# Two-bank wide projection blocks for the output projections, the MLP and the odd mixer, with a new PSUM split and an earlier GLA decay

A Trainium2 kernel in Tile, reviewed for correctness before it was run.

## The reference

~~~python
import jax, jax.numpy as jnp
from jax import lax
import numpy as np
D_MODEL = 2048
BATCH = 1
SEQ = 256
DEPTH = 2
CHUNK = 64
EPS = 1e-6
MIX_HALF = D_MODEL // 2
CONV_WIDTH = 3
CONV_DIM = MIX_HALF
ATT_HEADS = 8
ATT_HEAD_DIM = MIX_HALF // ATT_HEADS
ATT_PAST_CHUNKS = 8
ATT_BAND = (ATT_PAST_CHUNKS + 1) * CHUNK
REL_CLIP = 256
REL_TABLE = (CHUNK - 1) + REL_CLIP + 1
HGRN_HEADS = 8
HGRN_EXPAND = 128
HGRN_DK_TOTAL = HGRN_HEADS * HGRN_EXPAND
HGRN_DV_TOTAL = MIX_HALF
HGRN_DV = HGRN_DV_TOTAL // HGRN_HEADS
GLA_HEADS = 4
GLA_DV_TOTAL = MIX_HALF
GLA_DK_TOTAL = GLA_DV_TOTAL // 2
GLA_DK = GLA_DK_TOTAL // GLA_HEADS
GLA_DV = GLA_DV_TOTAL // GLA_HEADS
GLA_GATE_RANK = 16
GLA_GATE_NORMALIZER = 16.0
EVEN_SIZES = (CONV_DIM, CONV_DIM, CONV_DIM, MIX_HALF, MIX_HALF, MIX_HALF)
ODD_SIZES = (HGRN_DK_TOTAL, HGRN_DK_TOTAL, HGRN_DV_TOTAL, HGRN_DV_TOTAL,
             GLA_DK_TOTAL, GLA_DK_TOTAL, GLA_DV_TOTAL, GLA_DV_TOTAL, GLA_GATE_RANK)
EVEN_IN = 3 * CONV_DIM + 3 * MIX_HALF
ODD_IN = 2 * HGRN_DK_TOTAL + 2 * HGRN_DV_TOTAL + 2 * GLA_DK_TOTAL + 2 * GLA_DV_TOTAL + GLA_GATE_RANK
D_FF = 4 * D_MODEL
N_EVEN = (DEPTH + 1) // 2
N_ODD = DEPTH // 2
kernel_name = "hybrid_conv_chunkattn_hgrn2_gla_block"
def rmsnorm(x, g):
    x32 = x.astype(jnp.float32)
    y = x32 * lax.rsqrt(jnp.mean(x32 * x32, axis=-1, keepdims=True) + EPS)
    return (y * g.astype(jnp.float32)).astype(x.dtype)
def split_cols(t, sizes):
    idx = [int(v) for v in np.cumsum(sizes)[:-1]]
    return jnp.split(t, idx, axis=-1)
def short_conv_mixer(b_gate, c_gate, h, conv_w):
    u = c_gate * h
    s = u.shape[1]
    up = jnp.pad(u, ((0, 0), (CONV_WIDTH - 1, 0), (0, 0)))
    y = conv_w[0] * up[:, 0:s]
    for j in range(1, CONV_WIDTH):
        y = y + conv_w[j] * up[:, j:j + s]
    return b_gate * y
def chunked_band_attention(q, k, v, rel_bias):
    b, s, h, dh = q.shape
    nc = s // CHUNK
    pad = ((0, 0), (ATT_PAST_CHUNKS * CHUNK, 0), (0, 0), (0, 0))
    kp = jnp.pad(k, pad).reshape(b, nc + ATT_PAST_CHUNKS, CHUNK, h, dh)
    vp = jnp.pad(v, pad).reshape(b, nc + ATT_PAST_CHUNKS, CHUNK, h, dh)
    k_band = jnp.concatenate([kp[:, j:j + nc] for j in range(ATT_PAST_CHUNKS + 1)], axis=2)
    v_band = jnp.concatenate([vp[:, j:j + nc] for j in range(ATT_PAST_CHUNKS + 1)], axis=2)
    qc = q.reshape(b, nc, CHUNK, h, dh)
    scores = jnp.einsum('bnqhd,bnkhd->bhnqk', qc, k_band).astype(jnp.float32) * (dh ** -0.5)
    qi = np.arange(CHUNK)[:, None]
    ki = np.arange(ATT_BAND)[None, :]
    rel = ATT_PAST_CHUNKS * CHUNK + qi - ki
    idx = np.clip(rel, -(CHUNK - 1), REL_CLIP) + (CHUNK - 1)
    bias = rel_bias[:, idx].astype(jnp.float32)
    valid = (np.arange(nc)[:, None] + ki // CHUNK) >= ATT_PAST_CHUNKS
    scores = scores + bias[None, :, None]
    scores = jnp.where(valid[None, None, :, None, :], scores, -1e30)
    p = jax.nn.softmax(scores, axis=-1).astype(v.dtype)
    o = jnp.einsum('bhnqk,bnkhd->bnqhd', p, v_band)
    return o.reshape(b, s, h * dh)
def chunk_gated_recurrence(q, k, v, log_a):
    out_dtype = v.dtype
    b, s, h, dk = q.shape
    dv = v.shape[-1]
    nc = s // CHUNK
    def to_chunks(t):
        return t.astype(jnp.float32).reshape(b, nc, CHUNK, h, t.shape[-1]).transpose(1, 0, 3, 2, 4)
    qc, kc, vc = to_chunks(q), to_chunks(k), to_chunks(v)
    bc = jnp.cumsum(to_chunks(log_a), axis=3)
    causal = np.tril(np.ones((CHUNK, CHUNK), dtype=bool))[:, :, None]
    def step(state, inp):
        q_, k_, v_, b_ = inp
        diff = b_[:, :, :, None, :] - b_[:, :, None, :, :]
        decay = jnp.exp(jnp.where(causal, diff, -jnp.inf))
        scores = jnp.einsum('bhtd,bhsd,bhtsd->bhts', q_, k_, decay)
        o = jnp.einsum('bhts,bhse->bhte', scores, v_) + jnp.einsum('bhtd,bhde->bhte', q_ * jnp.exp(b_), state)
        b_last = b_[:, :, -1:, :]
        state = jnp.exp(b_last[:, :, 0, :])[..., None] * state + jnp.einsum('bhsd,bhse->bhde', k_ * jnp.exp(b_last - b_), v_)
        return state, o
    s0 = jnp.zeros((b, h, dk, dv), jnp.float32)
    _, o = lax.scan(step, s0, (qc, kc, vc, bc))
    return o.transpose(1, 0, 3, 2, 4).reshape(b, s, h, dv).astype(out_dtype)
def hgrn2_mixer(q_raw, f_raw, i_raw, g_raw, lb, norm_g):
    b, s, _ = q_raw.shape
    q = jax.nn.silu(q_raw).reshape(b, s, HGRN_HEADS, HGRN_EXPAND)
    f = lb + (1.0 - lb) * jax.nn.sigmoid(f_raw.astype(jnp.float32))
    log_f = jnp.log(f).reshape(b, s, HGRN_HEADS, HGRN_EXPAND)
    k = (1.0 - f).reshape(b, s, HGRN_HEADS, HGRN_EXPAND)
    i = i_raw.reshape(b, s, HGRN_HEADS, HGRN_DV)
    o = chunk_gated_recurrence(q, k, i, log_f)
    o = rmsnorm(o, norm_g.reshape(HGRN_HEADS, HGRN_DV)).reshape(b, s, HGRN_DV_TOTAL)
    return o * jax.nn.silu(g_raw)
def gla_mixer(q_raw, k_raw, v_raw, r_raw, a_lr, wa2, ba, norm_g):
    b, s, _ = q_raw.shape
    q = q_raw.reshape(b, s, GLA_HEADS, GLA_DK) * (GLA_DK ** -0.5)
    k = k_raw.reshape(b, s, GLA_HEADS, GLA_DK)
    v = v_raw.reshape(b, s, GLA_HEADS, GLA_DV)
    log_a = jax.nn.log_sigmoid((a_lr @ wa2 + ba).astype(jnp.float32)) / GLA_GATE_NORMALIZER
    o = chunk_gated_recurrence(q, k, v, log_a.reshape(b, s, GLA_HEADS, GLA_DK))
    o = rmsnorm(o, norm_g.reshape(GLA_HEADS, GLA_DV)).reshape(b, s, GLA_DV_TOTAL)
    return o * jax.nn.silu(r_raw)
def setup_inputs(seed: int = 0) -> dict:
    key = jax.random.key(seed)
    ks = jax.random.split(key, 16)
    f32 = jnp.float32
    nrm = lambda k, shape, sc: jax.random.normal(k, shape, f32) * sc
    return {
        "x": nrm(ks[0], (BATCH, SEQ, D_MODEL), 1.0),
        "norm_g": 1.0 + nrm(ks[1], (DEPTH, 4, D_MODEL), 0.02),
        "even_w_in": nrm(ks[2], (N_EVEN, D_MODEL, EVEN_IN), D_MODEL ** -0.5),
        "even_conv_w": nrm(ks[3], (N_EVEN, CONV_WIDTH, CONV_DIM), CONV_WIDTH ** -0.5),
        "even_rel_bias": nrm(ks[4], (N_EVEN, ATT_HEADS, REL_TABLE), 0.1),
        "even_w_out": nrm(ks[5], (N_EVEN, D_MODEL, D_MODEL), D_MODEL ** -0.5),
        "odd_w_in": nrm(ks[6], (N_ODD, D_MODEL, ODD_IN), D_MODEL ** -0.5),
        "hgrn_lb": nrm(ks[7], (DEPTH, HGRN_DK_TOTAL), 0.5),
        "hgrn_norm_g": 1.0 + nrm(ks[8], (N_ODD, HGRN_DV_TOTAL), 0.02),
        "gla_wa2": nrm(ks[9], (N_ODD, GLA_GATE_RANK, GLA_DK_TOTAL), GLA_GATE_RANK ** -0.5),
        "gla_ba": nrm(ks[10], (N_ODD, GLA_DK_TOTAL), 0.01),
        "gla_norm_g": 1.0 + nrm(ks[11], (N_ODD, GLA_DV_TOTAL), 0.02),
        "odd_w_out": nrm(ks[12], (N_ODD, D_MODEL, D_MODEL), D_MODEL ** -0.5),
        "mlp_w1": nrm(ks[13], (DEPTH, D_MODEL, D_FF), D_MODEL ** -0.5),
        "mlp_w2": nrm(ks[14], (DEPTH, D_FF, D_MODEL), D_FF ** -0.5),
    }
def reference(x, norm_g, even_w_in, even_conv_w, even_rel_bias, even_w_out,
              odd_w_in, hgrn_lb, hgrn_norm_g, gla_wa2, gla_ba, gla_norm_g, odd_w_out,
              mlp_w1, mlp_w2):
    b, s, _ = x.shape
    lb_soft = jax.nn.softmax(hgrn_lb.astype(jnp.float32), axis=0)
    lb_all = jnp.cumsum(lb_soft, axis=0) - lb_soft[0]
    h = x
    for l in range(DEPTH):
        g = norm_g[l]
        u = rmsnorm(h, g[0])
        if l % 2 == 0:
            e = l // 2
            proj = u @ even_w_in[e]
            b_gate, c_gate, hc, q, k, v = split_cols(proj, EVEN_SIZES)
            ya = short_conv_mixer(b_gate, c_gate, hc, even_conv_w[e])
            shp = (b, s, ATT_HEADS, ATT_HEAD_DIM)
            yb = chunked_band_attention(q.reshape(shp), k.reshape(shp), v.reshape(shp), even_rel_bias[e])
            y = jnp.concatenate([ya, yb], axis=-1) @ even_w_out[e]
        else:
            o_i = l // 2
            proj = u @ odd_w_in[o_i]
            hq, hf, hi, hg, gq, gk, gv, gr, ga = split_cols(proj, ODD_SIZES)
            yc = hgrn2_mixer(hq, hf, hi, hg, lb_all[l], hgrn_norm_g[o_i])
            yd = gla_mixer(gq, gk, gv, gr, ga, gla_wa2[o_i], gla_ba[o_i], gla_norm_g[o_i])
            y = jnp.concatenate([yc, yd], axis=-1) @ odd_w_out[o_i]
        h = h + rmsnorm(y, g[1])
        u = rmsnorm(h, g[2])
        z = jnp.square(jax.nn.relu(u @ mlp_w1[l])) @ mlp_w2[l]
        h = h + rmsnorm(z, g[3])
    return h
_drawn_inputs = setup_inputs
def setup_inputs(seed=0):
    import zlib
    import numpy as np
    out = dict(_drawn_inputs(seed))
    spreads = {}
    factors = {'even_rel_bias': 4.119, 'hgrn_norm_g': 64.0, 'gla_ba': 32.349, 'gla_norm_g': 62.97}
    for name, (base, spread) in spreads.items():
        noise = np.random.default_rng([zlib.crc32(name.encode()), seed]).standard_normal(out[name].shape)
        drawn = base * np.exp(spread * noise) if base else spread * noise
        out[name] = __import__('jax').numpy.asarray(drawn.astype(out[name].dtype))
    for name, factor in factors.items():
        out[name] = (out[name] * factor).astype(out[name].dtype)
    return out
~~~

## The kernel before

This version passed the check below.

Parts that the change does not touch are left out, as marked.

~~~python
from contextlib import ExitStack
import numpy as np
import concourse.bacc as bacc
import concourse.bass as bass
import concourse.tile as tile
from concourse import mybir
from concourse._compat import with_exitstack
from concourse.bass_utils import run_bass_kernel_spmd
F32 = mybir.dt.float32
F32R = mybir.dt.float32r
AF = mybir.ActivationFunctionType
ALU = mybir.AluOpType
AX = mybir.AxisListType
PSUM = bass.MemoryType.PSUM
P = 128
D = 2048
KT = D // P
EPS = 1e-6
NT = 2
SLAB = 2
RAW_BUFS = 3
W_BUFS = 8
LEAD = 6
X_BUFS = 1
ACC_BUFS = 3
AUX_BUFS = 5
TAIL = 4
LEVELS = (1, 2, 4, 8, 16, 32, 64)
NL = len(LEVELS)
LN_MAX = 2.0 ** 62
RATE = 0.4
WARM = 8
@with_exitstack
def trunk(ctx, tc, x, norm_g, e_win, rbf, e_wout, o_win, lbraw, smalls, wa2, ba, o_wout, w1, w2,
          c_ident, c_flip, c_mask, out):
    nc = tc.nc
    const = ctx.enter_context(tc.tile_pool(name="const", bufs=1))
    xtp = ctx.enter_context(tc.tile_pool(name="xtp", bufs=4))
    x2p = ctx.enter_context(tc.tile_pool(name="x2p", bufs=8))
    rawp = ctx.enter_context(tc.tile_pool(name="rawp", bufs=RAW_BUFS))
    wp = ctx.enter_context(tc.tile_pool(name="wp", bufs=W_BUFS))
    st = ctx.enter_context(tc.tile_pool(name="st", bufs=4))
    dram = ctx.enter_context(tc.tile_pool(name="dram", bufs=1, space=bass.MemoryType.DRAM))
    accp = ctx.enter_context(tc.tile_pool(name="accp", bufs=ACC_BUFS, space=PSUM))
    auxp = ctx.enter_context(tc.tile_pool(name="auxp", bufs=AUX_BUFS, space=PSUM))
    def aux():
        return auxp.tile([P, 512], F32, name="aux")
    nc.scalar.preload_act_table_set("natural_log_exp_and_others")
    ident = const.tile([P, P], F32, name="ident")
    nc.scalar.dma_start(out=ident, in_=c_ident)
    ng_rows = const.tile([P, P], F32, name="ng_rows")
    nc.gpsimd.dma_start(out=ng_rows, in_=norm_g.rearrange("l i (kt p) -> (l i kt) p", p=P))
    flip = const.tile([P, P], F32R, name="flip")
    sm_rows = const.tile([40, P], F32, name="sm_rows")
    ng_t = const.tile([P, P], F32, name="ng_t")
    sm_t = const.tile([P, 40], F32, name="sm_t")
    epst = const.tile([P, 1], F32, name="epst")
    nc.vector.memset(epst, EPS)
    def load_norms():
        ps = aux()
        nc.tensor.transpose(out=ps[:, 0:P], in_=ng_rows, identity=ident)
        nc.vector.tensor_copy(out=ng_t, in_=ps[:, 0:P])
    def load_smalls():
        nc.gpsimd.dma_start(out=flip, in_=c_flip)
        nc.gpsimd.dma_start(out=sm_rows, in_=smalls)
        ps = aux()
        nc.tensor.transpose(out=ps[:, 0:40], in_=sm_rows, identity=ident[0:40, 0:40])
        nc.vector.tensor_copy(out=sm_t, in_=ps[:, 0:40])
    lbd = dram.tile([2, 8, P], F32, name="lbd")
    def raw_tile():
        return rawp.tile([P, SLAB, 512], F32, name="raw")
    def prep_gla(pool):
        gcat = pool.tile([P, 16 * 32 + 96], F32R, name="gcat")
        wab = pool.tile([33, 512], F32, name="wab")
# ... lines 75 to 103 left out
    def rsqrt_of(ss, n, inv, base=None):
        a, b, c, d = base or (inv, -0.5 * inv, epst, -0.5 * EPS)
        hv = st.tile([P, n], F32, name="rs_v", bufs=4)
        nc.vector.tensor_scalar(out=hv, in0=ss, scalar1=b, scalar2=d, op0=ALU.mult, op1=ALU.add)
        r = st.tile([P, n], F32, name="rs_r", bufs=4)
        nc.scalar.activation(out=r, in_=ss, func=AF.Ln, scale=a, bias=c)
        nc.scalar.activation(out=r, in_=r, func=AF.Exp, scale=-0.5)
        a = st.tile([P, n], F32, name="rs_a", bufs=4)
# ... lines 112 to 116 left out
        o = st.tile([P, n], F32, name="rs_o", bufs=12)
        nc.vector.scalar_tensor_tensor(out=o, in0=a, scalar=1.5, in1=r, op0=ALU.add, op1=ALU.mult)
        return o
    def powers(r):
        r2 = st.tile([P, 1], F32, name="pw2")
        nc.vector.tensor_tensor(out=r2, in0=r, in1=r, op=ALU.mult)
        a, b = [st.tile([P, 1], F32, name="pw4" + n) for n in "ab"]
# ... lines 124 to 126 left out
    def base_of(ss, pre):
        t = total(ss)
        c, d = [st.tile([P, 1], F32, name="base" + n) for n in "cd"]
# ... lines 130 to 132 left out
    def total(ss):
        t = st.tile([P, 1], F32, name="rs_t")
        nc.vector.tensor_reduce(out=t, in_=ss, axis=AX.X, op=ALU.add)
        return t
    def pair(pool, tag, a, n):
        o = pool.tile([P, 2, a, n], F32R, name=tag)
        return o[:, 0], o[:, 1]
    def split4(pool, tag, ps, g=None, dst=None):
        hi, lo = dst or pair(pool, tag, 4, P)
        psv = ps.rearrange("p (k n) -> p k n", k=4)
        if g is None:
            nc.scalar.copy(out=hi, in_=psv)
            nc.vector.tensor_tensor(out=lo, in0=psv, in1=hi, op=ALU.subtract)
        else:
            for k in range(4):
                nc.scalar.activation(out=hi[:, k, :], in_=psv[:, k, :], func=AF.Copy, scale=g[:, k:k + 1])
            for k in range(4):
                nc.vector.scalar_tensor_tensor(out=lo[:, k, :], in0=psv[:, k, :], scalar=g[:, k:k + 1],
                                               in1=hi[:, k, :], op0=ALU.mult, op1=ALU.subtract)
        return hi, lo
    def transpose4(src, pool=auxp, name="aux"):
        ps = pool.tile([P, 512], F32, name=name)
        for k in range(4):
            nc.tensor.transpose(out=ps[:, k * P:(k + 1) * P], in_=src[:, k * P:(k + 1) * P], identity=ident)
        return ps
    class XT:
        def __init__(self):
            self.g = {}
        def put(self, t, kg, pair):
            self.g[(t, kg)] = pair
        def get(self, t, kt):
            hi, lo = self.g[(t, kt // 4)]
            return hi[:, kt % 4, :], lo[:, kt % 4, :]
    class XIn(XT):
        def __init__(self):
            super().__init__()
            self.full = {}
        def dst(self, t, kg):
            if kg not in self.full:
                self.full[kg] = xtp.tile([P, 4, 2, NT * P], F32R, name="xt")
            return [self.full[kg][:, :, i, t * P:(t + 1) * P] for i in range(2)]
        def both(self, kt):
            return self.full[kt // 4][:, kt % 4, :, :]
    class Block:
        def __init__(self, wv, n0, n, kts, lhs, evac):
            self.wv, self.n0, self.n, self.kts, self.lhs, self.evac = wv, n0, n, kts, lhs, evac
            self.ps = {}
            self.w = {}
            self.nslab = len(kts) // SLAB
        def load(self, s, extra=None):
            k0 = self.kts[s * SLAB]
            raw = rawp.tile([P, SLAB, 512], F32, name="raw")
            nc.sync.dma_start(out=raw[:, :, 0:self.n], in_=self.wv[:, k0:k0 + SLAB, self.n0:self.n0 + self.n])
            pool, tag, bufs = (wp, "w", W_BUFS) if extra is None else (extra, "x", X_BUFS)
            hi = pool.tile([P, SLAB, 512], F32R, name=tag + "hi", bufs=bufs)
            lo = pool.tile([P, SLAB, 512], F32R, name=tag + "lo", bufs=bufs)
            nc.scalar.copy(out=hi[:, :, 0:self.n], in_=raw[:, :, 0:self.n])
            nc.vector.tensor_tensor(out=lo[:, :, 0:self.n], in0=raw[:, :, 0:self.n], in1=hi[:, :, 0:self.n],
                                    op=ALU.subtract)
            self.w[s] = (hi, lo)
        def mm(self, s, t):
            if s == 0:
                self.ps[t] = accp.tile([P, 512], F32, name="acc")
            ps = self.ps[t][:, 0:self.n]
            hi, lo = self.w[s]
            for i in range(SLAB):
                xh, xl = self.lhs(t, self.kts[s * SLAB + i])
                first = s == 0 and i == 0
                last = s == self.nslab - 1 and i == SLAB - 1
                nc.tensor.matmul(ps, xh, hi[:, i, 0:self.n], start=first, stop=False)
                nc.tensor.matmul(ps, xh, lo[:, i, 0:self.n], start=False, stop=False)
                nc.tensor.matmul(ps, xl, hi[:, i, 0:self.n], start=False, stop=last)
            if s == self.nslab - 1:
                self.evac(t, self.ps.pop(t))
    class Hid(XT):
        def put2(self, kt, hi, lo):
            for i in range(2):
                self.g[kt + i] = (hi[:, i, :], lo[:, i, :])
        def get(self, t, kt):
            if kt in self.g:
                return [a[:, t * P:(t + 1) * P] for a in self.g[kt]]
            return super().get(t, kt)
    class UpBlock(Block):
        def __init__(self, wv, n0, n, kts, lhs, evac, banks=None):
            super().__init__(wv, n0, n, kts, lhs, evac)
            self.banks = banks or (lambda: [aux() for _ in range(4)])
        def mm(self, s, t):
            if t == 0:
                return
            if s == 0:
                self.ps = self.banks()
            hi, lo = self.w[s]
            for j in range(4):
                cs = slice(j * P, (j + 1) * P)
                for i in range(SLAB):
                    x = self.lhs(self.kts[s * SLAB + i])
                    first = s == 0 and i == 0
                    last = s == self.nslab - 1 and i == SLAB - 1
                    nc.tensor.matmul(self.ps[j], hi[:, i, cs], x, start=first, stop=False)
                    nc.tensor.matmul(self.ps[j][:, 0:NT * P], lo[:, i, cs], x[:, 0, :], start=False, stop=last)
                if s == self.nslab - 1:
                    self.evac(j, self.ps[j])
    def banks():
        return [accp.tile([P, 512], F32, name="acc") if j % 2 == 0 else aux() for j in range(4)]
    bg = []
    credit = [0.0]
    def step():
        if bg:
            try:
                next(bg[0])
            except StopIteration:
                bg.pop(0)
                step()
    soon = []
    def later(f, slabs=2):
        soon.append([slabs, f])
    def tick(n=1):
        due = []
        for e in list(soon):
            e[0] -= n
            if e[0] <= 0:
                soon.remove(e)
                due.append(e[1])
        for f in due:
            f()
    def drain():
        while soon:
            tick(99)
        while bg:
            step()
    def run(blocks, tail=0, between=None, extra=None, rate=0.0, hooks={}, lead=None):
        items = [(b, s) for b in blocks for s in range(b.nslab)]
        n = len(items) - tail
        n0 = 0
        if lead is not None:
            n0 = LEAD
            for i, (b, s) in enumerate(items[:n0]):
                b.load(s)
                for f in hooks.get(i, ()):
                    f()
                b.mm(s, 0)
            lead()
            for b, s in items[:n0]:
                b.mm(s, 1)
        for i, (b, s) in enumerate(items[n0:n], n0):
            b.load(s)
            for f in hooks.get(i, ()):
# ... lines 280 to 287 left out
        for t in range(NT):
# ... lines 289 to 292 left out
            if between is not None and t == 0:
                between(0)
    def wview(w):
        return w.rearrange("(kt p) n -> p kt n", p=P)
    ALLK = list(range(KT))
    def sumsq_of(src, jpool):
        ss = st.tile([P, 4], F32, name="ss4")
        for i in range(4):
            junk = jpool.tile([P, 512], F32, name="junk", bufs=1)
# ... lines 302 to 304 left out
    def prenorm_r(hh, jpool):
        return rsqrt_of(total(sumsq_of(hh, jpool)), 1, 1.0 / D)
    def prenorm(t, hh, l, i, X, jpool):
        prenorm_x(t, hh, l, i, X)
        return prenorm_r(hh, jpool)
    def prenorm_x(t, hh, l, i, X, kgs=range(4)):
        g = gcol(l, i)
        for kg in kgs:
            X.put(t, kg, split4(None, None, transpose4(hh[:, kg * 512:(kg + 1) * 512]), g[:, kg * 4:kg * 4 + 4],
                                X.dst(t, kg)))
    def add_post(t, y, r, h):
        for i in range(4):
            c = slice(i * 512, (i + 1) * 512)
            nc.vector.scalar_tensor_tensor(out=h[t][:, c], in0=y[t][:, c], scalar=r, in1=h[t][:, c],
                                           op0=ALU.mult, op1=ALU.add)
    def gbc_tile(pool, l, i):
        t = pool.tile([P, D], F32, name="gbc", bufs=1)
        def load(c):
            def f():
                cs = slice(c * 1024, (c + 1) * 1024)
                nc.sync.dma_start(out=t[:, cs], in_=norm_g[l, i, cs].partition_broadcast(P))
            return f
        return t, [load(0), load(1)]
    def out_proj(l, w, kts, X2, y, h, X, ypool, reload=()):
        gbc, gl = gbc_tile(ypool, l, 1)
        hooks = {2: gl[0:1], 5: gl[1:2]}
        for i, f in enumerate(reload):
            hooks[9 + 2 * i] = [f]
        ss = [st.tile([P, 4], F32, name="ssy") for _ in range(NT)]
        rst = {}
        def mk(nb):
            def evac(t, ps):
                c = slice(nb * 512, (nb + 1) * 512)
                junk = ypool.tile([P, 512], F32, name="junk", bufs=1)
                nc.scalar.activation(out=junk, in_=ps, func=AF.Square, accum_out=ss[t][:, nb:nb + 1])
                nc.vector.tensor_tensor(out=y[t][:, c], in0=ps, in1=gbc[:, c], op=ALU.mult)
            return evac
        def between(t):
            add_post(t, y, rsqrt_of(total(ss[t]), 1, 1.0 / D), h)
            rst[t] = prenorm(t, h[t], l, 2, X, ypool)
        run([Block(wview(w), nb * 512, 512, kts if nb == 0 else ALLK, X2.get, mk(nb)) for nb in range(4)],
            tail=TAIL, between=between, extra=ypool, hooks=hooks)
        return rst, lambda: between(1)
    def mlp(l, X, rst, y, ypool, between, lead):
        gbc, gl = gbc_tile(ypool, l, 3)
        hid = {}
        w1v, w2v = wview(w1[l]), wview(w2[l])
        ss = [st.tile([P, 4], F32, name="ssy") for _ in range(NT)]
        sl = [st.tile([P, 1], F32, name="ssl") for _ in range(NT)]
        NCH = 8
        pre, base = {}, {}
        def finish(t):
            between(t, rsqrt_of(sl[t], 1, None, base[t]))
        def lead_in():
            lead()
            for t in range(NT):
                pre[t] = powers(rst[t])
        def up(c):
            def mk(j):
                def evac(t, ps):
                    r = ypool.tile([P, 512], F32, name="relu", bufs=2)
                    nc.scalar.activation(out=r, in_=ps, func=AF.Relu)
                    r2 = ypool.tile([P, 512], F32, name="ulo", bufs=2)
                    nc.vector.tensor_tensor(out=r2, in0=r, in1=r, op=ALU.mult)
                    later(lambda: hid[c].put(t, c * 2 + j, split4(x2p, "x2", transpose4(r2, accp, "acc"))))
                return evac
            def mk_up(j):
                st2 = {}
                def evac(i, ps):
                    a = ypool.tile([P, 256], F32, name="ulo", bufs=2)
                    nc.scalar.copy(out=a, in_=ps[:, 256:512])
                    if i % 2 == 0:
                        st2["z"] = ypool.tile([P, 2, 256], F32, name="relu", bufs=2)
                    z = st2["z"]
                    nc.vector.tensor_tensor(out=z[:, i % 2, :], in0=ps[:, 0:256], in1=a, op=ALU.add)
                    if i % 2:
                        r2 = ypool.tile([P, 2, 256], F32, name="relu2", bufs=1)
                        nc.vector.scalar_tensor_tensor(out=r2, in0=z, scalar=0.0, in1=z, op0=ALU.max, op1=ALU.mult)
                        hi, lo = pair(x2p, "x2", 2, 256)
                        nc.scalar.copy(out=hi, in_=r2)
                        nc.vector.tensor_tensor(out=lo, in0=r2, in1=hi, op=ALU.subtract)
                        hid[c].put2(c * 8 + j * 4 + i - 1, hi, lo)
                return evac
            hid[c] = Hid()
            return [Block(w1v, (c * 2 + j) * 512, 512, ALLK, X.get, mk(j)) if c == 0 and j == 0 else
                    UpBlock(w1v, (c * 2 + j) * 512, 512, ALLK, X.both, mk_up(j)) for j in range(2)]
        def down(c):
            def mk(nb):
                def evac(t, ps):
                    cs = slice(nb * 512, (nb + 1) * 512)
                    if c == 0:
                        nc.scalar.copy(out=y[t][:, cs], in_=ps)
                    elif c < NCH - 1:
                        nc.vector.tensor_tensor(out=y[t][:, cs], in0=ps, in1=y[t][:, cs], op=ALU.add)
                    else:
                        z = ypool.tile([P, 512], F32, name="relu", bufs=2)
                        nc.vector.tensor_tensor(out=z, in0=ps, in1=y[t][:, cs], op=ALU.add)
                        junk = ypool.tile([P, 512], F32, name="junk", bufs=1)
                        s = sl[t] if nb == 3 else ss[t][:, nb:nb + 1]
                        nc.scalar.activation(out=junk, in_=z, func=AF.Square, accum_out=s)
                        nc.vector.scalar_tensor_tensor(out=y[t][:, cs], in0=z, scalar=pre[t][2],
                                                       in1=gbc[:, cs], op0=ALU.mult, op1=ALU.mult)
                        if nb == 2:
                            base[t] = base_of(ss[t][:, 0:3], pre[t])
                return evac
            return [Block(w2v, nb * 512, 512, list(range(c * 8, c * 8 + 8)), hid[c].get, mk(nb)) for nb in range(4)]
        run(up(0), lead=lead_in)
        for c in range(1, NCH):
            run(up(c), hooks={3: gl[0:1], 8: gl[1:2]} if c == 2 else {})
            run(down(c - 1))
        run(down(NCH - 1), tail=TAIL, between=finish, extra=ypool)
        return lambda: finish(1)
    hpool = tc.tile_pool(name="hpool", bufs=1)
    hp = hpool.__enter__()
    h = [hp.tile([P, D], F32, name=f"h{t}") for t in range(NT)]
    mixpool = tc.tile_pool(name="mix0", bufs=1)
    mp = mixpool.__enter__()
    X = XIn()
    rst = {}
    def load_x(t, kg):
        def f():
            c = slice(kg * 512, (kg + 1) * 512)
            nc.sync.dma_start(out=h[t][:, c], in_=x[t * P:(t + 1) * P, c])
        return f
    load_x(0, 0)()
    warm = mp.tile([P, 512], mybir.dt.bfloat16, name="warm")
    nc.vector.memset(warm, 0.0)
    ps = aux()
    for _ in range(WARM):
        nc.tensor.matmul(ps, warm[:, 0:P], warm, start=True, stop=True)
    start = {i: [] for i in range(8)}
    start[0] += [load_x(1, 0), load_norms]
    for kg in range(4):
        for t in range(NT):
            if kg:
                start[2 * kg - 2 + t].append(load_x(t, kg))
            start[2 * kg].append(lambda t=t, kg=kg: prenorm_x(t, h[t], 0, 0, X, [kg]))
    def start_norms():
        for t in range(NT):
            rst[t] = prenorm_r(h[t], mp)
    start[7].append(start_norms)
    X2 = Hid()
    even_mixer(tc, nc, mp, st, aux, x2p, X, X2, rst, e_win, rbf, sm_t, flip, ident, Block, UpBlock, banks, pair, run,
               wview, split4, ALLK, bg, drain, load_smalls, prep_odd, raw_tile,
               start)
    mixpool.__exit__(None, None, None)
    yp_cm = tc.tile_pool(name="yp0", bufs=1)
    yp = yp_cm.__enter__()
    y = [yp.tile([P, D], F32, name=f"y{t}") for t in range(NT)]
    X = XIn()
    rst, lead = out_proj(0, e_wout, list(range(8, 16)) + list(range(8)), X2, y, h, X, yp)
    X1 = XIn()
    rst1 = {}
    hsave = dram.tile([NT, P, D], F32, name="hsave")
# ... lines 459 to 464 left out
    yp_cm.__exit__(None, None, None)
    hpool.__exit__(None, None, None)
    mixpool = tc.tile_pool(name="mix1", bufs=1)
    mp = mixpool.__enter__()
    X2 = XT()
    odd_mixer(tc, nc, mp, st, aux, x2p, X1, X2, rst1, o_win, lbd, prep_gla, sm_t, ident, c_mask,
              Block, run, wview, split4, transpose4, rsqrt_of, ALLK, bg, later, drain)
    mixpool.__exit__(None, None, None)
    hpool = tc.tile_pool(name="hpool1", bufs=1)
    hp = hpool.__enter__()
    h = [hp.tile([P, D], F32, name=f"h{t}") for t in range(NT)]
    def reload_h(t, c):
        def f():
            nc.sync.dma_start(out=h[t][:, c], in_=hsave[t, :, c])
        return f
    reload = [reload_h(t, slice(i * 1024, (i + 1) * 1024)) for t in range(NT) for i in range(2)]
    yp_cm = tc.tile_pool(name="yp1", bufs=1)
    yp = yp_cm.__enter__()
    y = [yp.tile([P, D], F32, name=f"y{t}") for t in range(NT)]
    X = XIn()
    rst, lead = out_proj(1, o_wout, ALLK, X2, y, h, X, yp, reload)
    def between1(t, r):
        for i, c in enumerate((slice(0, 256), slice(256, 768), slice(768, 1280), slice(1280, 1792), slice(1792, 2048))):
            nc.vector.scalar_tensor_tensor(out=h[t][:, c], in0=y[t][:, c], scalar=r, in1=h[t][:, c],
                                           op0=ALU.mult, op1=ALU.add)
            (nc.scalar if i % 2 else nc.sync).dma_start(out=out[t * P:(t + 1) * P, c], in_=h[t][:, c])
    mlp(1, X, rst, y, yp, between1, lead)()
    yp_cm.__exit__(None, None, None)
    hpool.__exit__(None, None, None)
def even_mixer(tc, nc, mp, st, aux, x2p, X, X2, rst, w, rbf, sm_t, flip, ident, Block, UpBlock, banks, pair, run,
               wview, split4, ALLK, bg, drain, load_smalls, prep_odd, raw_tile,
               start):
    wv = wview(w)
    CONV0, C0, H0, Q0, K0, V0 = 0, 1024, 2048, 3072, 4096, 5120
    T = NT * P
    rbc = {}
    def spread_norms():
        ones = mp.tile([P, P], F32, name="ones", bufs=1)
        nc.gpsimd.memset(ones, 1.0)
        ps = aux()
        for t in range(NT):
            diag = mp.tile([P, P], F32, name="part", bufs=2)
            nc.vector.tensor_scalar(out=diag, in0=ident, scalar1=rst[t], scalar2=None, op0=ALU.mult)
            nc.tensor.matmul(ps[:, t * P:(t + 1) * P], ones, diag, start=True, stop=True)
        for n in ("q", "k", "u"):
            rbc[n] = mp.tile([P, T], F32, name="rbc" + n, bufs=1)
        nc.scalar.copy(out=rbc["k"], in_=ps[:, 0:T])
        nc.scalar.activation(out=rbc["q"], in_=ps[:, 0:T], func=AF.Copy, scale=float(P) ** -0.5)
        nc.vector.tensor_tensor(out=rbc["u"], in0=rbc["k"], in1=rbc["k"], op=ALU.mult)
    def joined(ps, out, scale=None):
        a = mp.tile([P, T], F32, name="part", bufs=2)
# ... lines 516 to 518 left out
        else:
            z = mp.tile([P, T], F32, name="whole", bufs=2)
            nc.vector.tensor_tensor(out=z, in0=ps[:, 0:T], in1=a, op=ALU.add)
            nc.vector.tensor_tensor(out=out, in0=z, in1=scale, op=ALU.mult)
    def attention(g):
        qT = mp.tile([P, 4, T], F32, name="qT", bufs=1)
        kT = mp.tile([P, 4, T], F32, name="kT", bufs=1)
        v = {}
        def ev_q(j, ps):
            joined(ps, qT[:, j, :], rbc["q"])
        def ev_k(j, ps):
            joined(ps, kT[:, j, :], rbc["k"])
        def load_bias():
# ... lines 532 to 535 left out
            bhi = mp.tile([P, 4, 256], F32R, name="bhi")
            blo = mp.tile([P, 4, 256], F32R, name="blo")
# ... lines 538 to 540 left out
        def attend(t):
# ... lines 542 to 544 left out
            pT = mp.tile([P, nk, 4, P], F32, name=f"pT{t}", bufs=1)
            for hb in range(0, 4, hpb):
# ... lines 547 to 555 left out
                nmax = st.tile([P, 4], F32, name="nmax")
                nc.vector.tensor_reduce(out=nmax[:, 0:hpb], in_=psv, axis=AX.X, op=ALU.max, negate=True)
                sums = st.tile([P, 4], F32, name="sums")
                pr = mp.tile([P, hpb, nk * P], F32, name="pr", bufs=2)
# ... lines 560 to 563 left out
                rs = st.tile([P, 4], F32, name="rsum")
# ... lines 565 to 580 left out
        def ev_v(t, ps):
            v[t] = mp.tile([P, 512], F32, name="v", bufs=2)
# ... lines 583 to 587 left out
        if g == 0:
# ... lines 589 to 591 left out
            bias[0] = load_bias()
            run([bq, bk])
        else:
            run([bq], rate=1.25)
            prep_odd()
            bias[0] = load_bias()
            run([bk, bv], rate=1.25)
        for t in range(NT):
            bg.append(attend(t))
    def convolution(g):
        uT = mp.tile([P, 4, 2 + T], F32, name="uT", bufs=1)
        nc.vector.memset(uT[:, :, 0:2], 0.0)
        c = mp.tile([P, 4, T], F32, name="kT", bufs=1)
        y = mp.tile([P, 4, T], F32, name="qT", bufs=1)
        def ev_c(j, ps):
            joined(ps, c[:, j, :], rbc["u"])
        def ev_h(j, ps):
# ... lines 609 to 612 left out
            for i in (1, 2):
                nc.vector.scalar_tensor_tensor(out=a, in0=u[:, i:i + T], scalar=w[i], in1=a,
                                               op0=ALU.mult, op1=ALU.add)
            nc.vector.tensor_tensor(out=a, in0=a, in1=rbc["k"], op=ALU.mult)
        def ev_b(j, ps):
            a = y[:, j, :]
            joined(ps, a, a)
            if j % 2:
                hi, lo = pair(x2p, "x2", 2, T)
                nc.scalar.copy(out=hi, in_=y[:, j - 1:j + 1, :])
                nc.vector.tensor_tensor(out=lo, in0=y[:, j - 1:j + 1, :], in1=hi, op=ALU.subtract)
                X2.put2(g * 4 + j - 1, hi, lo)
        run([UpBlock(wv, o + g * 512, 512, ALLK, X.both, ev, banks)
             for o, ev in ((C0, ev_c), (H0, ev_h), (CONV0, ev_b))], rate=1.25)
    for g in range(2):
        attention(g)
    for g in range(2):
        convolution(g)
    drain()
def odd_mixer(tc, nc, mp, st, aux, x2p, X, X2, rst, w, lbd, prep_gla, sm_t, ident, c_mask,
              Block, run, wview, split4, transpose4, rsqrt_of, ALLK, bg, later, drain):
    wv = wview(w)
    HQ, HF, HI, HG, GQ, GK, GV, GR = 0, 1024, 2048, 3072, 4096, 4608, 5120, 6144
    T = NT * P
    mask = mp.tile([P, NL, 64], mybir.dt.uint32, name="mask")
    nc.gpsimd.dma_start(out=mask.bitcast(F32), in_=c_mask)
    nrst, rq = {}, {}
    for t in range(NT):
        nrst[t] = st.tile([P, 1], F32, name="nrst")
        nc.vector.tensor_scalar(out=nrst[t], in0=rst[t], scalar1=-1.0, scalar2=None, op0=ALU.mult)
        rq[t] = st.tile([P, 1], F32, name="rq")
        nc.vector.tensor_scalar(out=rq[t], in0=rst[t], scalar1=float(P) ** -0.5, scalar2=None, op0=ALU.mult)
    def tmp():
        return mp.tile([P, 512], F32, name="tmp", bufs=4)
    def dots(q, k):
        d = st.tile([P, 4], F32, name="qk", bufs=4)
        pr = tmp()
        nc.vector.tensor_tensor(out=pr, in0=q, in1=k, op=ALU.mult)
        nc.vector.tensor_reduce(out=d, in_=pr.rearrange("p (h n) -> p h n", h=4), axis=AX.X, op=ALU.add)
        return d
    def heads(a, t):
# ... lines 654 to 656 left out
    def feature_major(name, pool, bufs):
        return pool.tile([P, 4 * T], F32, name=name, bufs=bufs)
    def scores(G):
        K, Q, B = G["K"], G["Q"], G["B"]
        sT = mp.tile([P, 8, P], F32, name="sT", bufs=1)
        nc.gpsimd.memset(sT, 0.0)
        G["S"] = sT
        prods = mp.tile([P, 4 * T], F32, name="prods", bufs=1)
        o = 0
        for l, wd in enumerate(LEVELS):
            ps = aux()
            m = P - wd
            for u in range(8):
                us = slice(u * P, (u + 1) * P)
                nc.tensor.matmul(ps[0:m, u * 64:(u + 1) * 64].rearrange("p (b n) -> p b n", n=wd),
                                 K[:, u * P:u * P + m],
                                 Q[:, us].rearrange("p (b two n) -> p b two n", two=2, n=wd)[:, :, 1, :],
# ... lines 674 to 680 left out
            if wd < 64:
# ... lines 682 to 691 left out
                B = nxt
# ... lines 693 to 703 left out
        cross = mp.tile([P, 4, P], F32, name="cross", bufs=1)
# ... lines 705 to 709 left out
    def attend(t, hds, dv, G, key):
# ... lines 711 to 718 left out
        o = mp.tile([P, 512], F32, name="o", bufs=2)
        ss = st.tile([P, 4], F32, name="sso", bufs=4)
# ... lines 721 to 724 left out
        for i in range(n):
            junk = mp.tile([P, 256], F32, name="junk", bufs=1)
# ... lines 727 to 748 left out
    def silu(t, ps, tag, bufs):
        o = mp.tile([P, 512], F32, name=tag, bufs=bufs)
# ... lines 751 to 753 left out
    def put_query(G, t, q):
        nc.vector.tensor_tensor(out=heads(G["Q"], t), in0=h4(transpose4(q)), in1=heads(G["B"], t), op=ALU.mult)
        G["qk"][t] = dots(q, G["k"][t])
        if t == 1:
            bg.append(scores(G))
    def group():
        return {"K": feature_major("x2", x2p, None), "Q": feature_major("x2", x2p, None),
                "B": feature_major("dec", mp, 1), "k": {}, "qk": {}, "v": {0: {}, 1: {}}}
    def hgrn(g):
        lb = [mp.tile([P, 512], F32, name="gate", bufs=4) for _ in range(2)]
# ... lines 764 to 766 left out
        G = group()
        def ev_f(t, ps):
            f = mp.tile([P, 512], F32, name="v", bufs=4)
            neg_sigmoid(ps, nrst[t], f)
            nc.vector.tensor_tensor(out=f, in0=f, in1=lb[1], op=ALU.mult)
            nc.vector.tensor_tensor(out=f, in0=f, in1=lb[0], op=ALU.add)
            later(lambda: put_forget(t, f))
        def put_forget(t, f):
            pt = h4(transpose4(f))
            nc.scalar.activation(out=heads(G["K"], t), in_=pt, func=AF.Identity, scale=-1.0, bias=1.0)
            nc.scalar.copy(out=heads(G["B"], t), in_=pt)
            G["k"][t] = f
            nc.scalar.activation(out=f, in_=f, func=AF.Identity, scale=-1.0, bias=1.0)
        def ev_q(t, ps):
            q = silu(t, ps, "gate", 4)
            later(lambda: put_query(G, t, q))
        def ev_i(t, ps):
            v = mp.tile([P, 512], F32, name="v", bufs=4)
            G["v"][0][t] = v
            nc.scalar.activation(out=v, in_=ps, func=AF.Copy, scale=rst[t])
            bg.append(task(attend, t, range(4), P, G, 0))
        def ev_g(t, ps):
            G["gate", 0, t] = silu(t, ps, "gate", 4)
            bg.append(task(finish, t, g, 4, P, G, 0))
        return [Block(wv, HF + g * 512, 512, ALLK, X.get, ev_f),
                Block(wv, HQ + g * 512, 512, ALLK, X.get, ev_q),
                Block(wv, HI + g * 512, 512, ALLK, X.get, ev_i),
                Block(wv, HG + g * 512, 512, ALLK, X.get, ev_g)]
    def gla():
        G = group()
        def ev_k(t, ps):
            k = mp.tile([P, 512], F32, name="v", bufs=4)
            G["k"][t] = k
            nc.scalar.activation(out=k, in_=ps, func=AF.Copy, scale=rst[t])
            later(lambda: nc.scalar.copy(out=heads(G["K"], t), in_=h4(transpose4(k))))
        def ev_q(t, ps):
            q = tmp()
            nc.scalar.activation(out=q, in_=ps, func=AF.Copy, scale=rq[t])
            later(lambda: put_query(G, t, q))
        def decay():
            ps = aux()
            for kt in range(16):
                for i in range(2):
                    nc.tensor.matmul(ps[:, 0:T], gcat[:, kt * 32:kt * 32 + P], X.both(kt)[:, i, :],
                                     start=kt == 0 and i == 0, stop=kt == 15 and i == 1)
            pr = aux()
            ones = mp.tile([P, 32], F32, name="ones")
            nc.gpsimd.memset(ones, 1.0)
            for t in range(NT):
                diag = mp.tile([P, P], F32, name="diag", bufs=2)
                nc.vector.tensor_scalar(out=diag, in0=ident, scalar1=rst[t], scalar2=None, op0=ALU.mult)
                nc.tensor.matmul(pr[0:32, t * P:(t + 1) * P], ones, diag, start=True, stop=True)
            gaT = mp.tile([33, T], F32, name="gaT")
            nc.gpsimd.memset(gaT[32:33, :], 1.0)
            nc.scalar.copy(out=gaT[0:32, :], in_=pr[0:32, 0:T])
            nc.vector.tensor_tensor(out=gaT[0:32, :], in0=ps[0:32, 0:T], in1=gaT[0:32, :], op=ALU.mult)
            for i in range(2):
                pz = aux()
                for hd in range(2):
                    nc.tensor.matmul(pz[:, hd * T:(hd + 1) * T], wab[:, (2 * i + hd) * P:(2 * i + hd + 1) * P], gaT,
                                     start=True, stop=True)
                e, x = tmp(), tmp()
                nc.scalar.activation(out=e, in_=pz, func=AF.Abs)
                nc.scalar.activation(out=e, in_=e, func=AF.Exp, scale=-1.0)
                nc.scalar.activation(out=x, in_=e, func=AF.Ln, bias=1.0)
                nc.vector.scalar_tensor_tensor(out=x, in0=pz, scalar=0.0, in1=x, op0=ALU.min, op1=ALU.subtract)
                nc.scalar.activation(out=G["B"][:, i * 512:(i + 1) * 512], in_=x, func=AF.Exp, scale=1.0 / 16.0)
        def mk_r(i):
            def ev(t, ps):
                G["gate", i, t] = silu(t, ps, "gate", 4)
            return ev
        def mk_v(i):
            def ev(t, ps):
                v = mp.tile([P, 512], F32, name="v", bufs=4)
                G["v"][i][t] = v
                nc.scalar.activation(out=v, in_=ps, func=AF.Copy, scale=rst[t])
                bg.append(task(attend, t, (2 * i, 2 * i + 1), 256, G, i))
                bg.append(task(finish, t, 2 + i, 2, 256, G, i))
            return ev
        return ([Block(wv, GK, 512, ALLK, X.get, ev_k)], decay,
                [Block(wv, GQ, 512, ALLK, X.get, ev_q)] +
                [Block(wv, GR + i * 512, 512, ALLK, X.get, mk_r(i)) for i in range(2)] +
                [Block(wv, GV + i * 512, 512, ALLK, X.get, mk_v(i)) for i in range(2)])
    run(hgrn(0), rate=RATE)
    gcat, wab = prep_gla(mp)
    run(hgrn(1), rate=RATE)
    first, decay, rest = gla()
    run(first, rate=RATE)
    decay()
    run(rest, rate=RATE)
    drain()
def _level_masks():
    idx = np.arange(P)
    mask = np.zeros((P, NL, 64), np.float32)
    for l, wd in enumerate(LEVELS):
        for j in range(64):
            mask[:, l, j] = (idx // (2 * wd) == j // wd) & (idx % (2 * wd) < wd)
    return mask
def kernel(x, norm_g, even_w_in, even_conv_w, even_rel_bias, even_w_out, odd_w_in, hgrn_lb, hgrn_norm_g,
# ... lines 866 to 887 left out
    }
    nc = bacc.Bacc("TRN2", target_bir_lowering=False, num_devices=1)
    args = [nc.dram_tensor(n, a.shape, mybir.dt.from_np(a.dtype), kind="ExternalInput").ap() for n, a in arrays.items()]
    args.append(nc.dram_tensor("out", (NT * P, D), F32, kind="ExternalOutput").ap())
# ... lines 892 to 896 left out
~~~

## The change

The change adds a `Wide` block that streams one k-tile of weights for two 512-column groups and accumulates them in two PSUM banks. Each stationary activation tile then serves at least two matmuls in a row. `Wide` replaces `Block` and `UpBlock` in `out_proj`, in both halves of the MLP and in the odd mixer, where it pairs projections such as forget with query. PSUM moves from 3 + 5 to 5 + 3 accumulator and auxiliary banks. MLP hidden tiles are all made token-major and transposed, and the GLA decay is computed before its projections.

~~~diff
--- before.py
+++ after.py
@@ -21,10 +21,10 @@
 RAW_BUFS = 3
 W_BUFS = 8
 LEAD = 6
 X_BUFS = 1
-ACC_BUFS = 3
-AUX_BUFS = 5
+ACC_BUFS = 5
+AUX_BUFS = 3
 TAIL = 4
 LEVELS = (1, 2, 4, 8, 16, 32, 64)
 NL = len(LEVELS)
 LN_MAX = 2.0 ** 62
@@ -178,12 +178,14 @@
             self.wv, self.n0, self.n, self.kts, self.lhs, self.evac = wv, n0, n, kts, lhs, evac
             self.ps = {}
             self.w = {}
             self.nslab = len(kts) // SLAB
+        def source(self, s):
+            k0 = self.kts[s * SLAB]
+            return self.wv[:, k0:k0 + SLAB, self.n0:self.n0 + self.n]
         def load(self, s, extra=None):
-            k0 = self.kts[s * SLAB]
             raw = rawp.tile([P, SLAB, 512], F32, name="raw")
-            nc.sync.dma_start(out=raw[:, :, 0:self.n], in_=self.wv[:, k0:k0 + SLAB, self.n0:self.n0 + self.n])
+            nc.sync.dma_start(out=raw[:, :, 0:self.n], in_=self.source(s))
             pool, tag, bufs = (wp, "w", W_BUFS) if extra is None else (extra, "x", X_BUFS)
             hi = pool.tile([P, SLAB, 512], F32R, name=tag + "hi", bufs=bufs)
             lo = pool.tile([P, SLAB, 512], F32R, name=tag + "lo", bufs=bufs)
             nc.scalar.copy(out=hi[:, :, 0:self.n], in_=raw[:, :, 0:self.n])
@@ -203,8 +205,36 @@
                 nc.tensor.matmul(ps, xh, lo[:, i, 0:self.n], start=False, stop=False)
                 nc.tensor.matmul(ps, xl, hi[:, i, 0:self.n], start=False, stop=last)
             if s == self.nslab - 1:
                 self.evac(t, self.ps.pop(t))
+    class Wide(Block):
+        def __init__(self, wv, n0, n1, kts, lhs, evac):
+            super().__init__(wv, n0, 512, kts, lhs, evac)
+            self.step = n1 - n0
+            self.nslab = len(kts)
+        def source(self, s):
+            k = self.kts[s]
+            if self.step == 512:
+                return self.wv[:, k:k + 1, self.n0:self.n0 + 1024].rearrange("p a (b n) -> p (a b) n", n=512)
+            a = self.wv[:, k, self.n0:self.n0 + 512]
+            return bass.AP(tensor=a.tensor, offset=a.offset, ap=[a.ap[0], [self.step, 2], [1, 512]])
+        def mm(self, s, t):
+            if s == 0:
+                self.ps[t] = [accp.tile([P, 512], F32, name="acc") for _ in range(2)]
+            ps = self.ps[t]
+            hi, lo = self.w[s]
+            xh, xl = self.lhs(t, self.kts[s])
+            first, last = s == 0, s == self.nslab - 1
+            nc.tensor.matmul(ps[0], xh, hi[:, 0, :], start=first, stop=False)
+            nc.tensor.matmul(ps[1], xh, hi[:, 1, :], start=first, stop=False)
+            nc.tensor.matmul(ps[0], xh, lo[:, 0, :], start=False, stop=False)
+            nc.tensor.matmul(ps[1], xh, lo[:, 1, :], start=False, stop=False)
+            nc.tensor.matmul(ps[0], xl, hi[:, 0, :], start=False, stop=last)
+            nc.tensor.matmul(ps[1], xl, hi[:, 1, :], start=False, stop=last)
+            if last:
+                for j, e in enumerate(self.evac):
+                    e(t, ps[j])
+                del self.ps[t]
     class Hid(XT):
         def put2(self, kt, hi, lo):
             for i in range(2):
                 self.g[kt + i] = (hi[:, i, :], lo[:, i, :])
@@ -232,9 +262,9 @@
                     nc.tensor.matmul(self.ps[j][:, 0:NT * P], lo[:, i, cs], x[:, 0, :], start=False, stop=last)
                 if s == self.nslab - 1:
                     self.evac(j, self.ps[j])
     def banks():
-        return [accp.tile([P, 512], F32, name="acc") if j % 2 == 0 else aux() for j in range(4)]
+        return [accp.tile([P, 512], F32, name="acc") if j < 3 else aux() for j in range(4)]
     bg = []
     credit = [0.0]
     def step():
         if bg:
@@ -341,10 +371,10 @@
             return evac
         def between(t):
             add_post(t, y, rsqrt_of(total(ss[t]), 1, 1.0 / D), h)
             rst[t] = prenorm(t, h[t], l, 2, X, ypool)
-        run([Block(wview(w), nb * 512, 512, kts if nb == 0 else ALLK, X2.get, mk(nb)) for nb in range(4)],
-            tail=TAIL, between=between, extra=ypool, hooks=hooks)
+        run([Wide(wview(w), nb * 512, nb * 512 + 512, kts if nb == 0 else ALLK, X2.get, [mk(nb), mk(nb + 1)])
+             for nb in (0, 2)], tail=TAIL, between=between, extra=ypool, hooks=hooks)
         return rst, lambda: between(1)
     def mlp(l, X, rst, y, ypool, between, lead):
         gbc, gl = gbc_tile(ypool, l, 3)
         hid = {}
@@ -363,32 +393,14 @@
             def mk(j):
                 def evac(t, ps):
                     r = ypool.tile([P, 512], F32, name="relu", bufs=2)
                     nc.scalar.activation(out=r, in_=ps, func=AF.Relu)
-                    r2 = ypool.tile([P, 512], F32, name="ulo", bufs=2)
+                    r2 = ypool.tile([P, 512], F32, name="ulo", bufs=4)
                     nc.vector.tensor_tensor(out=r2, in0=r, in1=r, op=ALU.mult)
-                    later(lambda: hid[c].put(t, c * 2 + j, split4(x2p, "x2", transpose4(r2, accp, "acc"))))
-                return evac
-            def mk_up(j):
-                st2 = {}
-                def evac(i, ps):
-                    a = ypool.tile([P, 256], F32, name="ulo", bufs=2)
-                    nc.scalar.copy(out=a, in_=ps[:, 256:512])
-                    if i % 2 == 0:
-                        st2["z"] = ypool.tile([P, 2, 256], F32, name="relu", bufs=2)
-                    z = st2["z"]
-                    nc.vector.tensor_tensor(out=z[:, i % 2, :], in0=ps[:, 0:256], in1=a, op=ALU.add)
-                    if i % 2:
-                        r2 = ypool.tile([P, 2, 256], F32, name="relu2", bufs=1)
-                        nc.vector.scalar_tensor_tensor(out=r2, in0=z, scalar=0.0, in1=z, op0=ALU.max, op1=ALU.mult)
-                        hi, lo = pair(x2p, "x2", 2, 256)
-                        nc.scalar.copy(out=hi, in_=r2)
-                        nc.vector.tensor_tensor(out=lo, in0=r2, in1=hi, op=ALU.subtract)
-                        hid[c].put2(c * 8 + j * 4 + i - 1, hi, lo)
+                    later(lambda: hid[c].put(t, c * 2 + j, split4(x2p, "x2", transpose4(r2))))
                 return evac
             hid[c] = Hid()
-            return [Block(w1v, (c * 2 + j) * 512, 512, ALLK, X.get, mk(j)) if c == 0 and j == 0 else
-                    UpBlock(w1v, (c * 2 + j) * 512, 512, ALLK, X.both, mk_up(j)) for j in range(2)]
+            return [Wide(w1v, c * 1024, c * 1024 + 512, ALLK, X.get, [mk(0), mk(1)])]
         def down(c):
             def mk(nb):
                 def evac(t, ps):
                     cs = slice(nb * 512, (nb + 1) * 512)
@@ -406,9 +418,10 @@
                                                        in1=gbc[:, cs], op0=ALU.mult, op1=ALU.mult)
                         if nb == 2:
                             base[t] = base_of(ss[t][:, 0:3], pre[t])
                 return evac
-            return [Block(w2v, nb * 512, 512, list(range(c * 8, c * 8 + 8)), hid[c].get, mk(nb)) for nb in range(4)]
+            return [Wide(w2v, nb * 512, nb * 512 + 512, list(range(c * 8, c * 8 + 8)), hid[c].get, [mk(nb), mk(nb + 1)])
+                    for nb in (0, 2)]
         run(up(0), lead=lead_in)
         for c in range(1, NCH):
             run(up(c), hooks={3: gl[0:1], 8: gl[1:2]} if c == 2 else {})
             run(down(c - 1))
@@ -467,9 +480,9 @@
     mixpool = tc.tile_pool(name="mix1", bufs=1)
     mp = mixpool.__enter__()
     X2 = XT()
     odd_mixer(tc, nc, mp, st, aux, x2p, X1, X2, rst1, o_win, lbd, prep_gla, sm_t, ident, c_mask,
-              Block, run, wview, split4, transpose4, rsqrt_of, ALLK, bg, later, drain)
+              Wide, run, wview, split4, transpose4, rsqrt_of, ALLK, bg, later, drain)
     mixpool.__exit__(None, None, None)
     hpool = tc.tile_pool(name="hpool1", bufs=1)
     hp = hpool.__enter__()
     h = [hp.tile([P, D], F32, name=f"h{t}") for t in range(NT)]
@@ -629,9 +642,9 @@
     for g in range(2):
         convolution(g)
     drain()
 def odd_mixer(tc, nc, mp, st, aux, x2p, X, X2, rst, w, lbd, prep_gla, sm_t, ident, c_mask,
-              Block, run, wview, split4, transpose4, rsqrt_of, ALLK, bg, later, drain):
+              Wide, run, wview, split4, transpose4, rsqrt_of, ALLK, bg, later, drain):
     wv = wview(w)
     HQ, HF, HI, HG, GQ, GK, GV, GR = 0, 1024, 2048, 3072, 4096, 4608, 5120, 6144
     T = NT * P
     mask = mp.tile([P, NL, 64], mybir.dt.uint32, name="mask")
@@ -787,12 +800,10 @@
             bg.append(task(attend, t, range(4), P, G, 0))
         def ev_g(t, ps):
             G["gate", 0, t] = silu(t, ps, "gate", 4)
             bg.append(task(finish, t, g, 4, P, G, 0))
-        return [Block(wv, HF + g * 512, 512, ALLK, X.get, ev_f),
-                Block(wv, HQ + g * 512, 512, ALLK, X.get, ev_q),
-                Block(wv, HI + g * 512, 512, ALLK, X.get, ev_i),
-                Block(wv, HG + g * 512, 512, ALLK, X.get, ev_g)]
+        return [Wide(wv, HF + g * 512, HQ + g * 512, ALLK, X.get, [ev_f, ev_q]),
+                Wide(wv, HI + g * 512, HG + g * 512, ALLK, X.get, [ev_i, ev_g])]
     def gla():
         G = group()
         def ev_k(t, ps):
             k = mp.tile([P, 512], F32, name="v", bufs=4)
@@ -842,19 +853,17 @@
                 nc.scalar.activation(out=v, in_=ps, func=AF.Copy, scale=rst[t])
                 bg.append(task(attend, t, (2 * i, 2 * i + 1), 256, G, i))
                 bg.append(task(finish, t, 2 + i, 2, 256, G, i))
             return ev
-        return ([Block(wv, GK, 512, ALLK, X.get, ev_k)], decay,
-                [Block(wv, GQ, 512, ALLK, X.get, ev_q)] +
-                [Block(wv, GR + i * 512, 512, ALLK, X.get, mk_r(i)) for i in range(2)] +
-                [Block(wv, GV + i * 512, 512, ALLK, X.get, mk_v(i)) for i in range(2)])
+        return decay, [Wide(wv, GK, GQ, ALLK, X.get, [ev_k, ev_q]),
+                       Wide(wv, GR, GR + 512, ALLK, X.get, [mk_r(0), mk_r(1)]),
+                       Wide(wv, GV, GV + 512, ALLK, X.get, [mk_v(0), mk_v(1)])]
     run(hgrn(0), rate=RATE)
     gcat, wab = prep_gla(mp)
     run(hgrn(1), rate=RATE)
-    first, decay, rest = gla()
-    run(first, rate=RATE)
+    decay, blocks = gla()
     decay()
-    run(rest, rate=RATE)
+    run(blocks, rate=RATE)
     drain()
 def _level_masks():
     idx = np.arange(P)
     mask = np.zeros((P, NL, 64), np.float32)
~~~

## The check

The check is the build for the chip, then a run in the instruction-level simulator with its race detector on. The run must end, and the outputs must be finite and agree with the reference within bounds. The ways it can end:

A. it passes
B. a data race: two accesses to the same memory (SBUF, PSUM or DRAM) that nothing orders, a PSUM bank conflict among them
C. a semaphore race: a wait that different increments can meet, or an increment or clear that is not ordered with a wait and can change what the wait sees
D. deadlock or hang: instructions wait on each other for ever, whether the build finds the cycle, the simulator stops, or the run times out
E. NaN or inf turns up in an output or on the way
F. wrong values: finite, but they differ from the reference by more than the check allows
G. a read of memory that was never written or still holds another tile's data, or an access out of bounds
H. the build refuses the kernel: no space, an operand or instruction that the hardware rules do not allow, or a check of the builder such as low-precision accumulation
I. the chip stops the program with an error

## The review, before the run

**PSUM banks.** 5 + 3 = 8 banks, so the budget still closes. A `Wide` holds two banks per t, four in all. The next block gets the fifth bank at once and the others as evacuations finish. The two groups are in separate banks, each with its own `start=first`, so neither clears the other's written bits (the Trainium skill, "PSUM — Partial Sum Buffer").

**Auxiliary banks, now three.**
- `decay` holds `ps` and `pr` together, then `pz`, so three suffice.
- `transpose4` and each visible `scores` level take one.
- `banks()` now takes three acc and one aux. If evacuation stalls on the single-buffered `qT`/`kT`, two successive UpBlocks hold two aux, leaving one for `attend`. That works if `attend` needs one at a time.
- `UpBlock`'s default still asks for four aux tiles and could never complete with three. The MLP was the visible user and is gone; `convolution` passes `banks`. The `bq`/`bk` constructors are not shown.

**Slots in the odd mixer.**
- `gate` (4): in the second group, the t=0 query is coded before the last reads of `lb`, in `ev_f` for t=1. The query can take a slot of the previous group's gates, which `finish` frees.
- `v` (4): GLA's four values wait for two keys, freed by `dots`, and two hgrn values, freed by `attend`. No cycle.
- `dec` (1): `decay` now precedes GK, so `scores` of the previous group may be emitted later. The two `x` tiles then hold two of four `tmp` slots, and nothing visible in `scores` takes `tmp`.
- `x2` (8): at most six group tiles plus outputs in rotation. `scores` frees K and Q before the last outputs need them.

**Deferred work.** `soon` is served in order: `put_forget(0)`, `put_query(0)`, `put_forget(1)`, `put_query(1)`. `B` and `G["k"][t]` therefore exist before each query. In GLA, `B` comes from the earlier `decay()`. `hid[c]` is filled one slab into the following run, before `down(c)`.

**Trip counts.** `out_proj` has 2 × 16 = 32 items, as before; `up` has 16, `down` 2 × 8 = 16, and GLA 3 × 16 = 48. Hook indices 2, 5, 9–15 and 3, 8 still precede their readers. `TAIL` and `LEAD` hold the same weight slots. `base_of` at nb 2 precedes the nb 3 evacuation.

**Layout and numerics.** `mk(j)` stores group `c * 2 + j`, and `Hid.get` falls back to `(t, kt // 4)`, which matches. The same three products are summed per k-tile. Column ranges stay inside: GR + 1024 = 7168 ≤ 7184.

**SBUF.** In the MLP phase, `relu2` (2 KiB) goes and `ulo` grows by 4 KiB, a net 2 KiB.
- Large pools: 32 + 32 + 12 + 64 + 16 = 156 KiB.
- `yp`: 16 + 8 + 2 + 4 + 8 + 8 = 46 KiB.
- `const` is about 2.7 KiB, and the visible `st` tags about 2.8 KiB at 32-byte padding.
- The total is near 207.5 of roughly 208 KiB. It fits, with only hundreds of bytes spare.

**Source patterns.** `Wide.source` deserves the least trust.
- `Wide(wv, HF + g * 512, HQ + g * 512, ...)` gives a step of 0 − 1024 = −1024, and GK/GQ gives −512. Both reach a hand-built DRAM pattern with a negative middle step. Every address lies inside the tensor and each run is 512 contiguous floats. Only a builder rule against negative DMA steps would refuse it.
- The 512 case merges `(a b)` with a of size one. A merge that does not skip unit dimensions would refuse it.

**Races and unwritten reads.** All waits come from Tile. `raw`, `hi` and `lo` are fully written before use, and inputs in DRAM are never written.

The open points are the negative step, the unit-dimension merge, the SBUF margin and the undisplayed aux users. None shows a definite break.

A 0.62, B 0.01, C 0.01, D 0.12, E 0.01, F 0.03, G 0.02, H 0.17, I 0.01

Forecast: A.

## The result

The version passed the check. It also gave the right result on a Trainium2 chip.

## Which parts matter

Each of these was run through the same check:

- the change without its part at lines 25 to 185 (from `ACC_BUFS = 3`) of the kernel before: was refused by the build ("IndexError: list index out of range /   line 466, in trunk: rst, lead = out_proj(0, e_wout, list(range(8, 16)) + list(range(8)), X2, y, h, X, yp) /   line 373, in out_proj: run([Wide(wview(w), nb * 512, nb * 512 + 512, kts if nb == 0 else ALLK, X2.get, [mk(nb), mk(nb + 1)])")
- the change without its part at lines 345 to 390 (from `run([Block(wview(w), nb * 512, 512, kts if nb == 0 else ALLK, X2.get, `) of the kernel before: passed the check

## Why

**The loader seam.** `Wide` inherits `load` from `Block` but counts one slab per k-tile (`self.nslab = len(kts)`). Its override of `source` keeps the two in step: `k = self.kts[s]`, one k-tile for two column groups. The first run with a part left out decides this. That run put the old `load` back, which never calls `source`: `Wide.source` stays defined but unused, and the old line `k0 = self.kts[s * SLAB]` serves `Wide` too. At s = 8 it asks for entry 16 of a 16-entry list, which fits the printed "IndexError: list index out of range" under `out_proj(0, ...)`. That run also restored the 3 + 5 bank split, but it stopped in Python first, so it says nothing about the split.

**Accumulator banks.** Each `Wide` takes two `acc` tiles per t, so four are open at once out of `ACC_BUFS = 5`. Each is its own tile with its own `start=first`, so two open groups never share a bank's written bits.

With three banks, the second tile of t = 1 would have no slot. A 16-slab `Wide` in the odd mixer has only `W_BUFS = 8` weight slots. The waiting matmuls would keep weights 0 to 7, while the three bank holders would need weight 8 to finish. By this count it deadlocks; not run.

**Auxiliary banks.** `AUX_BUFS = 3` is enough for the shipped code: `banks()` takes three `acc` and one `aux`, `decay` needs `ps`, `pr` and then `pz`, and `transpose4` needs one.

The second run is stronger. It brings back `UpBlock(w1v, (c * 2 + j) * 512, 512, ALLK, X.both, mk_up(j))` with no `banks`, hence four `aux` tiles against three slots, and it passed. The code gives a reason. That block has 16 / 2 = 8 slabs and there are eight weight slots. Three banks can therefore run through all slabs while the fourth waits, since other ready work may be reordered. Then an evacuation frees a slot. With fewer weight slots this escape would close; not run.

**Column pairing.** `source` takes the merged view only for `self.step == 512`. `HF`/`HQ` gives −1024 and `GK`/`GQ` gives −512, so both use the hand-built pattern `[self.step, 2]`. The build accepted the negative step and the values agree. A test on the absolute step would have loaded `GK` and the first `GV` columns for the pair `GK`/`GQ`, giving wrong values; not run.

**Order of deferred work.** `[ev_f, ev_q]` queues `put_forget` before `put_query` for the same t, and `tick` serves `soon` in list order. `put_query` reads `G["k"][t]`, which `put_forget` sets. With the two evacuators and their columns exchanged, that dictionary read would come first and fail while the kernel is traced; not run. In GLA the order is `ev_k` then `ev_q`, and `decay()` writes `G["B"]` before the blocks run.

**MLP hidden tiles.** The last slab of an `up` block makes four `r2` tiles, and `ulo` has `bufs=4`. Their transposes now go to `aux`, away from the accumulators. `put(t, c * 2 + j, ...)` and `Hid.get` index the same group. The second run, with the older `up` and `out_proj` blocks, passed as well, so neither form is needed for the pass.

**SBUF.** The passing build shows that the net 2 KiB of `ulo` against `relu2` fits; it does not show how much is spare.

**Not settled.** No run isolates the 5 + 3 split, the odd-mixer pairing or the earlier `decay()`. How many steps of the previous `scores` are still queued when `decay()` is traced depends on lines left out.

## On a chip

The version also gave the right result on a Trainium2 chip, which adds one observation on hardware to the simulator pass. PSUM bank collisions, which the Trainium skill ("PSUM — Partial Sum Buffer") describes as unarbitrated errors on hardware, are already among the faults that the check looks for. Nothing shown speaks of repeated runs, other inputs or speed.

## The review in hindsight

The forecast was right. What decided it was counting four open `acc` tiles against five slots and bounding the negative-step pattern as lying inside the tensor. The review then kept the doubts as odds, not as a finding. It also named `Wide.source` as the place of least trust, and the run in which `load` no longer called `source` was the one the build refused, though by an index error and not through the pattern steps.

One statement is wrong: "`UpBlock`'s default still asks for four aux tiles and could never complete with three." The second run restored exactly that use with `AUX_BUFS = 3` and passed. The step did not count how far the other banks can get while one matmul waits for its bank. The lines to compare were `self.nslab = len(kts) // SLAB`, eight slabs, and `W_BUFS = 8`. Eight weight slots let the other three banks finish while the fourth waits. The forecast did not rest on that statement, because the visible use had been removed.

## What to carry to other kernels

When a subclass changes what a loop index means, check every inherited method that uses the index; the run whose inherited `load` still used `s * SLAB` failed on exactly that. When PSUM slots are moved between pools, a block that asks for more tiles than slots is not a deadlock by itself where the scheduler may reorder other ready work. Count whether the tiles that do hold slots can finish with the weight buffers that the waiting work keeps alive; the run with four `aux` tiles on three slots passed, and that count offers a reason.
